# A change to a kernel

A Trainium2 kernel in raw Bass. Each change is traced through the code before it is run; then its result is given, and at the end why.

## The inputs

From the reference program:

~~~python
D_MODEL = 1024
BATCH = 1
SEQ = 2048
DEPTH = 1
D_MIX = D_MODEL
HEAD_DIM = 64
W_A = D_MIX // 4
W_B = D_MIX // 4
W_C = D_MIX - W_A - W_B
N_HEADS_A = W_A // HEAD_DIM
N_Q_HEADS = W_C // HEAD_DIM
GQA_GROUP = 4
N_KV_HEADS = N_Q_HEADS // GQA_GROUP
KV_W = N_KV_HEADS * HEAD_DIM
CHUNK = 128
CONV_WIDTH = 31
CONV_PAD = CONV_WIDTH // 2
WINDOW = 128
BLOCK = 128
N_BUCKETS = 32
MAX_DISTANCE = 128
LN_EPS = 1e-5
NEG_INF = -1e30
DEEPNORM_ALPHA = (2 * DEPTH) ** 0.25
DEEPNORM_BETA = (8 * DEPTH) ** -0.25
SPLITS = (W_A, W_A, W_A,
          W_B, W_B, W_B,
          W_C, KV_W, KV_W, W_C)
D_IN = 3 * W_A + 3 * W_B + 2 * W_C + 2 * KV_W
ATTN_WIDTH = 3 * D_MODEL // 4
N_ATTN_HEADS = ATTN_WIDTH // HEAD_DIM
CONV_WIDTH_2 = D_MODEL - ATTN_WIDTH
MIX_WIDTH = ATTN_WIDTH + CONV_WIDTH_2
IN_WIDTH = 4 * ATTN_WIDTH + 4 * CONV_WIDTH_2
CONV_K = 3
DILATED_PATTERNS = ((128, 1), (512, 4), (2048, 16))
ROPE_THETA = 10000.0
NORM_EPS = 1e-6
_drawn_inputs = setup_inputs
def setup_inputs(seed=0):
    out = dict(first_inputs(seed))
    for name, value in second_inputs(seed + 1).items():
        if name != "x":
            out[name + "_2"] = value
    return out
def setup_inputs(seed=0):
    import zlib
    import numpy as np
    out = dict(_drawn_inputs(seed))
    spreads = {}
    factors = {'gmlp_ln_g': 7.308,
     'gmlp_ln_b': 8.0,
     'b_spatial': 3.601,
     'conv_b': 8.0,
     'conv_ln_g': 6.17,
     'conv_ln_b': 8.0,
     'attn_sink': 64.0,
     'rel_bias': 3.238,
     'norm_pre_g_2': 3.735,
     'norm_post_g_2': 46.444}
    for name, (base, spread) in spreads.items():
        noise = np.random.default_rng([zlib.crc32(name.encode()), seed]).standard_normal(out[name].shape)
        drawn = base * np.exp(spread * noise) if base else spread * noise
        out[name] = __import__('jax').numpy.asarray(drawn.astype(out[name].dtype))
    for name, factor in factors.items():
        out[name] = (out[name] * factor).astype(out[name].dtype)
    return out
~~~

## The kernel

This version passes the check below. Parts that the changes do not touch are left out, as marked.

~~~python
import concourse.bass as bass
from concourse import mybir
F32 = mybir.dt.float32
FR = mybir.dt.float32r
FH = mybir.dt.float16
BF = mybir.dt.bfloat16
ALU = mybir.AluOpType
ACT = mybir.ActivationFunctionType
S, D = 2048, 1024
NT = S // 128
NEG = -1e30
LN_EPS = 1e-5
RMS_EPS = 1e-6
DEEPNORM = 2 ** 0.25
PATTERNS = (1, 4, 16)
PSCALE = 1024.0
# ... lines 17 to 35 left out
    def wait(self, *after):
        for sem, n in flat(after):
            if self.seen.get(sem, 0) < n:
                self.seen[sem] = n
                self.eng.wait_ge(sem.h, n)
    def do(self, fn, *after, sem=None, by=1):
        self.wait(*after)
        ins = fn(self.eng)
        if sem is None:
            return None
        ins.then_inc(sem.h, by)
        return sem.bump(by)
class Ring:
    def __init__(self, bufs, sems=None):
        self.bufs, self.sems = bufs, sems
        self.free = [[] for _ in bufs]
        self.i = -1
    def take(self):
        self.i = (self.i + 1) % len(self.bufs)
        free, self.free[self.i] = self.free[self.i], []
        return self.i, self.bufs[self.i], free
def two_block_program(nc, A, out, ctx, stack):
    pe, act, dve, pool, sp = (Queue(e) for e in (nc.tensor, nc.scalar, nc.vector, nc.gpsimd, nc.sync))
    queues = (pe, act, dve, pool, sp)
    sems = []
# ... lines 61 to 64 left out
    def scratch(name, shape, dt=F32):
        return nc.dram_tensor("scr_" + name, shape, dt, kind="Internal").ap()
    def f(ap):
        return ap.bitcast(F32)
    p_tr, p_mm, p_s, p_pt, p_o = (sem("pe_" + n) for n in ("tr", "mm", "s", "pt", "o"))
    a_ev, a_hi, a_ex, a_pt = (sem("act_" + n) for n in ("ev", "hi", "ex", "pt"))
    d_st, d_ev, d_lo, d_mx, d_nm, d_pt, d_cv = (sem("dve_" + n) for n in ("st", "ev", "lo", "mx", "nm", "pt", "cv"))
    g_pw, g_w, g_el = (sem("pool_" + n) for n in ("pw", "w", "el"))
    m_const = sem("dma_const")
    slot_sems = {}
    def slots(name, n):
        if name not in slot_sems:
            slot_sems[name] = [sem(f"dma_{name}{i}") for i in range(n)]
        return slot_sems[name]
    marked = {}
    def phase_end():
        new = [(s, s.n) for s in sems if s.n > marked.get(s, 0)]
# ... lines 82 to 85 left out
    def sb(name, shape, dt=F32, scope=ctx):
        return scope.enter_context(nc.sbuf_tensor(name, shape, dt))
    banks = [ctx.enter_context(nc.psum_tensor(f"bank{i}", [128, 512], F32)) for i in range(8)]
    bank_free = [[] for _ in range(8)]
    class Banks:
        def __init__(self, ids):
            self.ids, self.i = ids, -1
        def take(self):
            self.i = (self.i + 1) % len(self.ids)
            b = self.ids[self.i]
            free, bank_free[b] = bank_free[b], []
            return b, banks[b], free
    def copy_hi(q):
        return (lambda e, o, i: e.activation(o, i, ACT.Copy)) if q is act else (lambda e, o, i: e.tensor_copy(o, i))
    ident = sb("ident", [128, 128])
    sink = sb("sink", [128, 8])
# ... lines 102 to 113 left out
    for dst, src in (
        (ident[:], A["c_ident"]),
        (sink[:], A["attn_sink"].partition_broadcast(128).rearrange("p a h -> p (a h)")),
        (gT[:], A["ln_in_g"].rearrange("(t p) -> p t", p=128)),
        (bT[:], A["ln_in_b"].rearrange("(t p) -> p t", p=128)),
        (g2T[:], A["norm_pre_g_2"].rearrange("(t p) -> p t", p=128)),
# ... lines 120 to 191 left out
        def __init__(self, tag, scope, w, n=2, width=256):
# ... lines 193 to 196 left out
        def load(self, cols, hi=None, lo=None):
            i, raw, free = self.raw.take()
            at = 0
            for c, n in cols:
                t = sp.do(lambda e, raw=raw, at=at, c=c, n=n: e.dma_start(raw[:, :, at:at + n], self.w[:, :, c:c + n]),
                          free, sem=self.raw.sems[i], by=16)
                at += n
            j = None
            hfree = []
            if hi is None:
                j, hb, hfree = self.hi.take()
                hi, lo = hb[:], self.lo[j][:]
            t_h = pool.do(lambda e, raw=raw, hi=hi: e.tensor_copy(hi, raw[:]), t, hfree, sem=g_w)
            t_l = pool.do(lambda e, raw=raw, hi=hi, lo=lo: e.tensor_tensor(lo, raw[:], f(hi), ALU.subtract), t_h, sem=g_w)
            self.raw.free[i] = [t_l]
            return j, hi, lo, t_l
# ... lines 213 to 221 left out
    class Dense:
        def __init__(self, weights, xh, xl, bk):
            self.w, self.xh, self.xl, self.bk, self.loaded = weights, xh, xl, bk, []
        def load(self, chunk):
            self.loaded.append((chunk, self.w.load(chunk[0])))
        def group(self, chunk, w, g, ready=None):
            (cols, kind, evacuate), (j, wh, wl, t_w) = chunk, w
            xh, xl = self.xh, self.xl
            pe.wait(t_w, ready)
            steps = {"f": ("f0", "f1"), "n": ("n0", "n1"), "fv": ("f0", "v")}[kind]
            for step in steps:
                b, bank, bfree = self.bk.take()
                pe.wait(bfree)
                if step[0] == "f":
                    u = int(step[1])
                    fs, ss = slice(128 * u, 128 * u + 128), slice(512 * g, 512 * g + 512)
                    t = products(bank[:], lambda k: (wh[:, k, fs], wl[:, k, fs]), lambda k: (xh[:, k, ss], xl[:, k, ss]), 8, p_mm)
                    i = 4 * u + g
                elif step[0] == "n":
                    i = 2 * g + int(step[1])
                    for u in range(2):
                        ss = slice(256 * i + 128 * u, 256 * i + 128 * u + 128)
                        t = products(bank[:, 256 * u:256 * u + 256], lambda k: (xh[:, k, ss], xl[:, k, ss]),
                                     lambda k: (wh[:, k, :], wl[:, k, :]), 8, p_mm)
                else:
                    i = 4 + g
                    for u in range(4):
                        ss = slice(512 * g + 128 * u, 512 * g + 128 * u + 128)
                        t = products(bank[:, 128 * u:128 * u + 128], lambda k: (xh[:, k, ss], xl[:, k, ss]),
                                     lambda k: (wh[:, k, 128:256], wl[:, k, 128:256]), 8, p_mm)
                bank_free[b] = flat_list(evacuate(bank, i, t))
                self.w.hi.free[j] = [t]
        def run(self, chunks, then=None):
# ... lines 255 to 257 left out
            for n, c in enumerate(chunks):
                if n + 1 < len(order):
                    self.load(order[n + 1])
                chunk, w = self.loaded.pop(0)
# ... lines 262 to 264 left out
        def run_with_norm(self, norm, first, then):
            for c in first:
                self.load(c)
            norm.scale(0)
            for g in range(4):
# ... lines 270 to 279 stand in the diff
        def __init__(self, tag, scope, n=3, t=2):
            self.f = Ring([sb(f"{tag}s{i}", [128, 512], scope=scope) for i in range(n)], slots("sf", 4))
            self.h = Ring([sb(f"{tag}sh{i}", [128, 512], FR, scope=scope) for i in range(2)], slots("sh", 2))
            self.l = Ring([sb(f"{tag}sl{i}", [128, 512], FR, scope=scope) for i in range(2)], slots("sl", 2))
            self.t = Ring([sb(f"{tag}st{i}", [128, 512], scope=scope) for i in range(t)])
        def store(self, ring, i, buf, dst, src, after):
            t = sp.do(lambda e: e.dma_start(dst, src), after, sem=ring.sems[i], by=16)
# ... lines 287 to 289 left out
        def plain(self, dst_of, func, scale=1.0):
            def evacuate(bank, i, t):
                j, buf, free = self.f.take()
                t1 = act.do(lambda e: e.activation(buf[:], bank[:], func, scale=scale), t, free, sem=a_ev)
# ... lines 294 to 297 left out
        def silu2(self, dst_of):
            def evacuate(bank, i, t):
# ... lines 300 to 302 left out
                t2 = dve.do(lambda e: e.scalar_tensor_tensor(buf[:], tb[:], 1.0, bank[:], ALU.add, ALU.mult), t1, free, sem=d_ev)
# ... lines 304 to 308 left out
        def split(self, src, scale, t, hi_dst, lo_dst, shape=None):
# ... lines 310 to 344 left out
    qh, ql = scratch("qh", [512, S]), scratch("ql", [512, S])
    kh, kl = scratch("kh", [128, S]), scratch("kl", [128, S])
# ... lines 347 to 398 left out
                        t1 = act.do(lambda e: e.activation(ain[:, cols], bank[:], ACT.Copy, scale=0.5), t, conv_state["free"], sem=a_ev)
# ... lines 400 to 439 left out
    with stack() as s1:
# ... lines 441 to 458 left out
                def load(i, dst, src):
                    return sp.do(lambda e: e.dma_start(dst, src), sem=ld[i], by=16)
# ... lines 461 to 528 left out
        with stack() as sc:
            bias = sb("bias", [128, 8, 384], scope=sc)
            with stack() as s2:
# ... lines 532 to 543 left out
                t4 = pe.do(lambda e, bank=bank: e.matmul(bank[0:8, :], relb[:], oneh[:], start=True, stop=True), bfree, t1, t2, sem=p_mm)
                t5 = dve.do(lambda e, bank=bank: e.tensor_tensor(tt[:], bank[0:8, :], mrow[:], ALU.add), t4, t3, sem=d_ev)
                bank_free[b] = [t5]
                t6 = sp.do(lambda e: e.dma_start(toep, tt[:]), t5, sem=ld[3], by=16)
                for h in range(8):
                    src = bass.AP(toep.tensor, h * 512, [[1, 128], [1, 384]])
                    t7 = sp.do(lambda e, src=src, h=h: e.dma_start(brev[:, h, :], src), t6, sem=ld[4], by=16)
                for h in range(8):
                    b, bank, bfree = bk.take()
                    t8 = pe.do(lambda e, h=h, bank=bank: e.matmul(bank[:, 0:384], flip[:], brev[:, h, :], start=True, stop=True), bfree, t7, t_fl, sem=p_mm)
                    t9 = act.do(lambda e, h=h, bank=bank: e.activation(bias[:, h, :], bank[:, 0:384], ACT.Copy, scale=-1.0), t8, sem=a_ev)
                    bank_free[b] = [t9]
                phase_end()
            kT = [sb(f"kT{n}", [128, S], FR, scope=sc) for n in ("A", "B", "l")]
# ... lines 558 to 569 stand in the diff
            t_k = sp.do(lambda e: e.dma_start(f(kT[2][:]), kl), sem=ld[0], by=16)
# ... lines 571 to 642 stand in the diff
                                                      m_[:, 3, :].unsqueeze(2).to_broadcast([128, 8, 64]), ALU.mult), t4, t, sem=d_ev)
                bank_free[b] = [t5]
                mx.free[qs["mxi"]] = [t5]
                i, g, gfree = qs["gate"]
# ... lines 647 to 683 stand in the diff
            wl_ = sb(f"{tag}L", [128, 8, D], FR, scope=scope)
            raw = Ring([sb(f"{tag}R{i}", [128, 8, 256], scope=scope) for i in range(2)], slots("w", 2))
            wv = w.rearrange("(t p) n -> p t n", p=128)
            toks = []
            for c in range(4):
                i, r, free = raw.take()
                cs = slice(256 * c, 256 * c + 256)
                t = sp.do(lambda e, r=r, cs=cs: e.dma_start(r[:], wv[:, :, cs]), free, sem=raw.sems[i], by=16)
                t1 = act.do(lambda e, r=r, cs=cs: e.activation(wh_[:, :, cs], r[:], ACT.Copy), t, sem=a_hi)
                t2 = dve.do(lambda e, r=r, cs=cs: e.tensor_tensor(wl_[:, :, cs], r[:], f(wh_[:, :, cs]), ALU.subtract), t1, sem=d_lo)
# ... lines 694 to 745 left out
                    t_n = pool.do(lambda e, xb=xb: e.tensor_tensor(xb[:], xb[:], bc["pb"][:], ALU.add), t_n, sem=g_el)
# ... lines 747 to 751 left out
    k2h, k2l = scratch("k2h", [768, S]), scratch("k2l", [768, S])
    v23 = scratch("v23", [S, 12 * 192], BF)
    sg2 = scratch("sg2", [S, 768])
    c2h, c2l = scratch("c2h", [256, S]), scratch("c2l", [256, S])
    part = [[scratch(f"part{i}_{j}", [S, 132]) for j in range(6)] for i in range(3)]
    y2 = scratch("y2", [S, 768])
    with stack() as sc:
# ... lines 759 to 773 left out
        with stack() as s2:
            stg = Stage("s2", s2, n=0)
            cosT = sb("cosT", [128, S], scope=s2)
# ... lines 777 to 780 left out
            t_cs = sp.do(lambda e: e.dma_start(cosT[:], A["c_cos"]), sem=ld[0], by=16)
            t_cs = sp.do(lambda e: e.dma_start(sinT[:], A["c_sin"]), sem=ld[0], by=16)
            rbk = Banks([6, 7])
            rope_todo = []
            def rope_flush():
                while rope_todo:
                    (k, qb, t1, dh, dl, r, c) = rope_todo.pop(0)
                    rb, rbank, rfree = rbk.take()
                    t2 = pe.do(lambda e: e.matmul(rbank[:], rotm[:], qb[:], start=True, stop=True), t1, rfree, t_rot, sem=p_mm)
# ... lines 790 to 796 stand in the diff
            def rope_evac(dh, dl, r0, scale):
                def evacuate(bank, i, t):
                    r, c = r0 + 128 * (i // 4), 512 * (i % 4)
                    rope_flush()
                    k, qb, qfree = qf.take()
                    t1 = act.do(lambda e: e.activation(qb[:], bank[:], ACT.Copy, scale=scale), t, qfree, sem=a_ev)
# ... lines 803 to 815 left out
        with stack() as s2:
# ... lines 817 to 829 left out
                        state[i] = act.do(lambda e: e.activation(uin[:, cols], bank[:], ACT.Copy), t, cs["free"], sem=a_ev)
# ... lines 831 to 841 left out
            def bg_chunk(c):
                state = {}
                def evacuate(bank, i, t):
# ... lines 845 to 849 left out
                    k, tb, tfree = stg.t.take()
                    t1 = act.do(lambda e: e.activation(tb[:], bank[:], ACT.Tanh, scale=0.5), t, tfree, sem=a_ev)
                    t2 = dve.do(lambda e: e.scalar_tensor_tensor(tb[:], tb[:], 1.0, bank[:], ALU.add, ALU.mult), t1, sem=d_cv)
                    t3 = dve.do(lambda e: e.scalar_tensor_tensor(tb[:], tb[:], 0.5, acc[:, cols], ALU.mult, ALU.mult), t2, state[i - 4], sem=d_cv)
                    t4 = stg.split(tb[:], 1.0, t3, c2h[128 * c:128 * c + 128, cols], c2l[128 * c:128 * c + 128, cols])
# ... lines 855 to 858 left out
            gates = [([(G2 + 256 * c, 256)], "n", stg.silu2(nat(sg2, 256 * c))) for c in range(3)]
            chunks = [hc0, ([(B2, 128), (GC2, 128)], "f", bg_chunk(0)), gates[0],
                      ([(H2 + 128, 128), (C2 + 128, 128)], "f", hc_chunk(1)), ([(B2 + 128, 128), (GC2 + 128, 128)], "f", bg_chunk(1)),
                      *gates[1:]]
            mm.run(chunks)
            phase_end()
    with stack() as sc:
# ... lines 866 to 883 stand in the diff
                rows = slice(128 * j + 64 * hh, 128 * j + 64 * hh + 64)
                for r in range(2):
                    half = slice(64 * r, 64 * r + 64)
                    sp.do(lambda e: e.dma_start(f(buf[hh][half, :]), (q2h, q2l)[hh ^ r][rows, :]), free, sem=qk.sems[i], by=16)
                    sp.do(lambda e: e.dma_start(f(buf[2 + hh][half, :]), k2h[rows, :]), sem=qk.sems[i], by=16)
            t = sp.do(lambda e: e.dma_start(f(buf[4][:]), k2l[128 * j:128 * j + 128, :]), sem=qk.sems[i], by=16)
            return (i, buf, t)
        def rows_of(x, d, c, n):
            nb = NT // d
            v = x.rearrange("(b p r) c -> r p b c", p=128, r=d)
            if d == 16:
                yield slice(0, 16), x.rearrange("(p r) c -> p r c", r=16)[:, :, c:c + n]
            else:
                for r in range(d):
                    yield slice(r * nb, r * nb + nb), v[r][:, :, c:c + n]
        def load_values(j, d):
            i, buf, free = vr.take()
            for gs, view in rows_of(v23, d, 384 * j, 384):
                t = sp.do(lambda e: e.dma_start(buf[:, gs, :], view), free, sem=vr.sems[i], by=16)
            return (i, buf, t)
        def scores2(un):
            j, d, g, pair, val, o = un
            nb = NT // d
            r, b = g // nb, g % nb
            nk = 2 if b else 1
            w = 128 * nk
# ... lines 910 to 967 stand in the diff
                    pc = slice(w * hh + 128 * c, w * hh + 128 * c + 128)
                    for m, (a, part_) in enumerate(((ph, 0), (ph, 1), (ph, 2), (pl, 0), (pl, 1))):
                        vc = slice(192 * hh + 64 * part_, 192 * hh + 64 * part_ + 64)
                        first, last = c == 0 and m == 0, c == nk - 1 and m == 4
                        t = pe.do(lambda e: e.matmul(dst, a[:, pc], vt[:, v0 + c, vc], start=first, stop=last), sem=p_o if last and hh else None)
            pth.free[i] = [t]
            if g % 4 == 3:
                t5 = act.do(lambda e, buf=o["buf"]: e.activation(buf[:, g - 3:g + 1, 0:128], bank[:].rearrange("p (g c) -> p g c", g=4), ACT.Copy),
                            t, o["free"], sem=a_ev)
                bank_free[bnk] = [t5]
            if g == 15:
# ... lines 979 to 1046 stand in the diff
            oi, obuf, ofree = ob.take()
# ... lines 1048 to 1063 stand in the diff
        yn = Ring([sb(f"yn{i}", [128, 4, 768], scope=sc) for i in range(2)], slots("yn", 2))
        yt2 = Ring([[sb(f"y2t{n}{i}", [128, 8, 512], FR, scope=sc) for n in "hl"] for i in range(2)], slots("y2", 2))
        pg = sb("pg2", [128, D], scope=sc)
        xr = Ring([sb(f"x2r{i}", [128, D], scope=sc) for i in range(2)], slots("xr", 2))
        yo_ = Ring([sb(f"yo{i}", [128, D], scope=sc) for i in range(2)], slots("out", 2))
# ... lines 1069 to 1071 left out
        tbk, mbk = Banks([0, 1]), Banks([2, 3, 4, 5, 6, 7])
        def turn(g):
            i, yb, free = yn.take()
            t_y = sp.do(lambda e: e.dma_start(yb[:], y2[512 * g:512 * g + 512, :].rearrange("(t p) c -> p t c", p=128)), free, sem=yn.sems[i], by=16)
# ... lines 1076 to 1079 left out
            for k in range(6):
# ... lines 1081 to 1086 left out
                t2 = dve.do(lambda e, k=k, bank=bank: e.tensor_tensor(ytl[:, k, :], bank[:], f(yth[:, k, :]), ALU.subtract), t1, sem=d_lo)
# ... lines 1088 to 1166 left out
~~~

## The check

Each version is built for the chip and then run in the instruction-level simulator with its race detector on. The run must end, and the outputs must be finite and agree with the reference within bounds. A version can fail by a data race, a semaphore race, a deadlock, NaN or inf, wrong values, a read of memory that it has not written, or a refusal by the build. The simulator fills memory that was never written with NaN and refuses most reads of bytes that still belong to an earlier tile.

## Change 1, to the kernel above

~~~diff
--- before.py
+++ after.py
@@ -270,10 +270,12 @@
                 t = norm.turn(g, self.bk)
                 if g < 3:
                     norm.scale(g + 1)
-                for chunk, w in self.loaded[:2]:
-                    self.group(chunk, w, g, t)
+                pair = self.loaded[:2]
+                self.group(*pair[0], g, t)
+                if g == 3:
+                    self.load(then)
+                self.group(*pair[1], g, t)
             self.loaded = self.loaded[2:]
-            self.load(then)
     def flat_list(x):
         return list(flat(x if isinstance(x, list) else [x]))
     class Stage:
@@ -558,12 +560,12 @@
             vt = sb("vt", [128, NT, 2 * 192], BF, scope=sc)
             nsink = sb("nsink", [128, 8], scope=sc)
             qring = Ring([[sb(f"qT{n}{i}", [128, 4, 512], FR, scope=sc) for n in "AB"] for i in range(2)], slots("q", 2))
-            gring = Ring([sb(f"cg{i}", [128, 512], scope=sc) for i in range(2)], slots("cg", 2))
-            smr = Ring([sb(f"sm{i}", [128, 384], scope=sc) for i in range(4)])
-            pr = Ring([sb(f"pr{i}", [128, 384], scope=sc) for i in range(4)])
+            gring = Ring([sb(f"cg{i}", [128, 512], scope=sc) for i in range(3)], slots("cg", 3))
+            smr = Ring([sb(f"sm{i}", [128, 384], scope=sc) for i in range(3)])
+            pr = Ring([sb(f"pr{i}", [128, 384], scope=sc) for i in range(5)])
             pth = Ring([sb(f"pth{i}", [128, 384], FH, scope=sc) for i in range(4)])
             ptl = [sb(f"ptl{i}", [128, 384], FH, scope=sc) for i in range(4)]
-            mx = Ring([sb(f"mx{i}", [128, 5, 8], scope=sc) for i in range(2)])
+            mx = Ring([sb(f"mx{i}", [128, 5, 8], scope=sc) for i in range(3)])
             for g in range(2):
                 for r in range(2):
                     sp.do(lambda e: e.dma_start(f(kT[g][64 * r:64 * r + 64, :]), kh[64 * g:64 * g + 64, :]), sem=ld[0], by=16)
@@ -571,72 +573,75 @@
             t_v = sp.do(lambda e: e.dma_start(vt[:], v3.rearrange("(t p) c -> p t c", p=128)), sem=ld[1], by=16)
             t_ns = dve.do(lambda e: e.tensor_scalar(nsink[:], sink[:], -1.0, None, ALU.mult), sem=d_nm)
             sbk, tbk, obk = Banks([0, 1, 2, 3]), Banks([4, 5]), Banks([6, 7])
-            pend = []
-            qs = None
-            def scores(n, j, qs):
+            def scores(n, h, qs):
                 lo_t, hi_t = max(n - 1, 0), min(n + 2, NT)
                 w = 128 * (hi_t - lo_t)
                 off = 128 * (lo_t - n + 1)
-                qq, t_q = qs["buf"], qs["t"]
-                bs_ = [sbk.take() for _ in range(2)]
-                pe.wait(t_q, t_k, bs_[0][2], bs_[1][2])
+                hh, j = h // 4, h % 4
+                q, pp = qs["buf"][hh], slice(64 * hh, 64 * hh + 64)
+                b, bank, bfree = sbk.take()
+                pe.wait(qs["t"], t_k, bfree)
                 qc, kc = slice(128 * (n % 4), 128 * (n % 4) + 128), slice(128 * lo_t, 128 * lo_t + w)
-                ts = []
-                for hh in range(2):
-                    pp, bank = slice(64 * hh, 64 * hh + 64), bs_[hh][1]
-                    pe.do(lambda e: e.matmul(bank[:, 0:w], qq[hh][:, j, qc], kT[hh][:, kc], start=True, stop=False))
-                    ts.append(pe.do(lambda e: e.matmul(bank[:, 0:w], qq[hh][pp, j, qc], kT[2][pp, kc], start=False, stop=True), sem=p_s))
-                qs["last"] = ts[1]
+                pe.do(lambda e: e.matmul(bank[:, 0:w], q[:, j, qc], kT[hh][:, kc], start=True, stop=False))
+                t = pe.do(lambda e: e.matmul(bank[:, 0:w], q[pp, j, qc], kT[2][pp, kc], start=False, stop=True), sem=p_s)
+                qs["last"] = t
                 m_ = qs["mx"]
-                out_ = []
-                for hh in range(2):
-                    h = j + 4 * hh
-                    b, bank, _ = bs_[hh]
-                    i, sm, free = smr.take()
-                    t2 = dve.do(lambda e: e.tensor_tensor_reduce(
-                        sm[:, 0:w], bank[:, 0:w], bias[:, h, off:off + w], 1.0, nsink[:, h:h + 1], ALU.add, ALU.min, m_[:, 0, h:h + 1]),
-                        ts[hh], t_ns, free, qs["mxfree"], sem=d_mx)
-                    bank_free[b] = [t2]
-                    k, pb, pfree = pr.take()
-                    t4 = act.do(lambda e: e.activation(
-                        pb[:, 0:w], sm[:, 0:w], ACT.Exp, bias=m_[:, 0, h:h + 1], scale=-1.0, accum_out=m_[:, 2, h:h + 1]),
-                        t2, pfree, qs["mxfree"], sem=a_ex)
-                    smr.free[i] = [t4]
-                    out_.append((n, h, lo_t, hi_t, w, k, pb, t4, qs))
-                return out_
-            def weigh(n, h, lo_t, hi_t, w, k, pb, t4, qs):
+                i, sm, free = smr.take()
+                t2 = dve.do(lambda e: e.tensor_tensor_reduce(
+                    sm[:, 0:w], bank[:, 0:w], bias[:, h, off:off + w], 1.0, nsink[:, h:h + 1], ALU.add, ALU.min, m_[:, 0, h:h + 1]),
+                    t, t_ns, free, qs["mxfree"], sem=d_mx)
+                bank_free[b] = [t2]
+                return {"n": n, "h": h, "t0": lo_t, "nk": hi_t - lo_t, "w": w, "qs": qs, "sm": (i, sm), "t_sm": t2}
+            def exps(u):
+                w, h, qs, (i, sm) = u["w"], u["h"], u["qs"], u["sm"]
+                m_ = qs["mx"]
+                k, pb, pfree = pr.take()
+                t = act.do(lambda e: e.activation(
+                    pb[:, 0:w], sm[:, 0:w], ACT.Exp, bias=m_[:, 0, h:h + 1], scale=-1.0, accum_out=m_[:, 2, h:h + 1]),
+                    u["t_sm"], pfree, qs["mxfree"], sem=a_ex)
+                smr.free[i] = [t]
+                u["p"], u["t_p"] = (k, pb), t
+                if h == 7:
+                    qs["t_ex"] = t
+                    t1 = dve.do(lambda e: e.tensor_tensor(m_[:, 3, :], sink[:], m_[:, 0, :], ALU.add), u["t_sm"], sem=d_nm)
+                    qs["t_sink"] = act.do(lambda e: e.activation(m_[:, 4, :], m_[:, 3, :], ACT.Exp), t1, sem=a_ev)
+            def turn1(u):
+                w, (k, pb) = u["w"], u["p"]
                 b, bank, bfree = tbk.take()
-                pe.wait(bfree, t4)
-                for c in range(hi_t - lo_t):
-                    t = pe.do(lambda e, c=c, bank=bank: e.transpose(bank[:, 128 * c:128 * c + 128], pb[:, 128 * c:128 * c + 128], ident[:]),
-                              sem=p_pt if c == hi_t - lo_t - 1 else None)
+                pe.wait(bfree, u["t_p"])
+                for c in range(u["nk"]):
+                    t = pe.do(lambda e: e.transpose(bank[:, 128 * c:128 * c + 128], pb[:, 128 * c:128 * c + 128], ident[:]),
+                              sem=p_pt if c == u["nk"] - 1 else None)
                 pr.free[k] = [t]
                 i, ph, pfree = pth.take()
+                u["t_h"] = act.do(lambda e: e.activation(ph[:, 0:w], bank[:, 0:w], ACT.Copy, scale=PSCALE), t, pfree, sem=a_pt)
+                u["ph"], u["tb"] = (i, ph), (b, bank)
+            def rest1(u):
+                w, (i, ph), (b, bank) = u["w"], u["ph"], u["tb"]
                 pl = ptl[i]
-                t1 = act.do(lambda e: e.activation(ph[:, 0:w], bank[:, 0:w], ACT.Copy, scale=PSCALE), t, pfree, sem=a_pt)
-                t2 = dve.do(lambda e: e.scalar_tensor_tensor(pl[:, 0:w], bank[:, 0:w], PSCALE, ph[:, 0:w], ALU.mult, ALU.subtract), t1, sem=d_pt)
-                bank_free[b] = [t2]
-                return (n, h, lo_t, hi_t, i, ph, pl, t1, t2, qs)
-            def gather(n, h, lo_t, hi_t, i, ph, pl, t1, t2, qs):
+                u["t_l"] = dve.do(lambda e: e.scalar_tensor_tensor(pl[:, 0:w], bank[:, 0:w], PSCALE, ph[:, 0:w], ALU.mult, ALU.subtract),
+                                  u["t_h"], sem=d_pt)
+                bank_free[b] = [u["t_l"]]
+            def gather(u):
+                h, qs, (i, ph) = u["h"], u["qs"], u["ph"]
+                pl = ptl[i]
+                if h == 0:
+                    qs["obank"] = obk.take()
                 dst = qs["obank"][1][:, 64 * h:64 * h + 64]
-                pe.wait(t1, t2, t_v, qs["obank"][2])
-                for c in range(hi_t - lo_t):
+                pe.wait(u["t_h"], u["t_l"], t_v, qs["obank"][2])
+                for c in range(u["nk"]):
                     pc = slice(128 * c, 128 * c + 128)
                     for m, (a, part) in enumerate(((ph, 0), (ph, 1), (ph, 2), (pl, 0), (pl, 1))):
                         v0 = 192 * (h // 4) + 64 * part
-                        last = c == hi_t - lo_t - 1 and m == 4
-                        t = pe.do(lambda e: e.matmul(dst, a[:, pc], vt[:, lo_t + c, v0:v0 + 64], start=(c == 0 and m == 0), stop=last),
+                        last = c == u["nk"] - 1 and m == 4
+                        t = pe.do(lambda e: e.matmul(dst, a[:, pc], vt[:, u["t0"] + c, v0:v0 + 64], start=(c == 0 and m == 0), stop=last),
                                   sem=p_o if last else None)
                 pth.free[i] = [t]
-                qs["heads"] += 1
-                if qs["heads"] == 8:
-                    finish(n, t, qs)
+                if h == 7:
+                    finish(u["n"], t, qs)
             def finish(n, t, qs):
                 m_, b, bank = qs["mx"], *qs["obank"][:2]
-                t_ex = (a_ex, qs["ex"])
-                t1 = dve.do(lambda e: e.tensor_tensor(m_[:, 3, :], sink[:], m_[:, 0, :], ALU.add), sem=d_nm)
-                t2 = act.do(lambda e: e.activation(m_[:, 4, :], m_[:, 3, :], ACT.Exp), t1, sem=a_ev)
-                t3 = dve.do(lambda e: e.tensor_tensor(m_[:, 2, :], m_[:, 2, :], m_[:, 4, :], ALU.add), t2, t_ex, sem=d_nm)
+                t3 = dve.do(lambda e: e.tensor_tensor(m_[:, 2, :], m_[:, 2, :], m_[:, 4, :], ALU.add), qs["t_sink"], qs["t_ex"], sem=d_nm)
                 t4 = dve.do(lambda e: e.reciprocal(m_[:, 3, :], m_[:, 2, :]), t3, sem=d_nm)
                 yv = Y[:, n, 512:1024].rearrange("p (h d) -> p h d", h=8)
                 t5 = dve.do(lambda e: e.tensor_tensor(yv, bank[:].rearrange("p (h d) -> p h d", h=8),
@@ -647,37 +652,44 @@
                 t6 = dve.do(lambda e: e.scalar_tensor_tensor(Y[:, n, 512:1024], Y[:, n, 512:1024], 0.5 / PSCALE, g[:], ALU.mult, ALU.mult),
                             t5, qs["t_gate"], sem=d_ev)
                 gring.free[i] = [t6]
-            stage1, stage2 = [], []
+            flight = []
             def step(new):
-                nonlocal stage1, stage2
-                for u_ in stage2:
-                    gather(*u_)
-                stage2 = [weigh(*u_) for u_ in stage1]
-                stage1 = new
-            qbuf = None
+                flight.insert(0, scores(*new) if new else None)
+                old = flight[3] if len(flight) > 3 else None
+                if old:
+                    turn1(old)
+                if flight[0]:
+                    exps(flight[0])
+                if old:
+                    rest1(old)
+                if len(flight) > 5:
+                    done = flight.pop()
+                    if done:
+                        gather(done)
+            def load_queries(g):
+                i, buf, free = qring.take()
+                cols = slice(512 * g, 512 * g + 512)
+                for hh in range(2):
+                    for r in range(2):
+                        src = (qh, ql)[hh ^ r][:, cols].rearrange("(j h p) s -> h p j s", h=2, p=64)[hh]
+                        t_q = sp.do(lambda e: e.dma_start(f(buf[hh][64 * r:64 * r + 64, :, :]), src), free, sem=qring.sems[i], by=16)
+                return (i, buf, t_q)
+            next_q = load_queries(0)
             for n in range(NT):
                 if n % 4 == 0:
-                    if qbuf is not None:
-                        qring.free[qbuf[0]] = [last_s]
-                    i, buf, free = qring.take()
-                    cols = slice(512 * (n // 4), 512 * (n // 4) + 512)
-                    for hh in range(2):
-                        for r in range(2):
-                            src = (qh, ql)[hh ^ r][:, cols].rearrange("(j h p) s -> h p j s", h=2, p=64)[hh]
-                            t_q = sp.do(lambda e: e.dma_start(f(buf[hh][64 * r:64 * r + 64, :, :]), src), free, sem=qring.sems[i], by=16)
-                    qbuf = (i, buf, t_q)
+                    qbuf = next_q
+                if n % 4 == 1 and n < 13:
+                    next_q = load_queries(n // 4 + 1)
                 mi, m_, mfree = mx.take()
                 gi = gring.take()
                 t_gate = sp.do(lambda e, n=n, g=gi[1]: e.dma_start(g[:], scg[128 * n:128 * n + 128, :]), gi[2], sem=gring.sems[gi[0]], by=16)
-                qs = {"buf": qbuf[1], "t": qbuf[2], "mx": m_, "mxi": mi, "mxfree": mfree, "gate": gi, "t_gate": t_gate,
-                      "obank": obk.take(), "heads": 0}
-                for j in range(4):
-                    new = scores(n, j, qs)
-                    qs["ex"] = a_ex.n
-                    step(new)
-                last_s = qs["last"]
-            step([])
-            step([])
+                qs = {"buf": qbuf[1], "t": qbuf[2], "mx": m_, "mxi": mi, "mxfree": mfree, "gate": gi, "t_gate": t_gate}
+                for h in range(8):
+                    step((n, h, qs))
+                if n % 4 == 3:
+                    qring.free[qbuf[0]] = [qs["last"]]
+            for _ in range(5):
+                step(None)
             phase_end()
         def split_weights(tag, scope, w):
             wh_ = sb(f"{tag}H", [128, 8, D], FR, scope=scope)
@@ -790,7 +802,7 @@
                     m, tb, tfree = stg.t.take()
                     t3 = dve.do(lambda e: e.tensor_tensor(tb[:], rbank[:], sinT[:, c:c + 512], ALU.mult), t2, tfree, t_cs, sem=d_ev)
                     bank_free[rb] = [t3]
-                    t4 = pool.do(lambda e: e.tensor_tensor(qb[:], qb[:], cosT[:, c:c + 512], ALU.mult), t2, t_cs, sem=g_el)
+                    t4 = dve.do(lambda e: e.tensor_tensor(qb[:], qb[:], cosT[:, c:c + 512], ALU.mult), t2, t_cs, sem=d_ev)
                     t5 = dve.do(lambda e: e.tensor_tensor(qb[:], qb[:], tb[:], ALU.add), t3, t4, sem=d_ev)
                     stg.t.free[m] = [t5]
                     qf.free[k] = [stg.split(qb[:], 1.0, t5, dh[r:r + 128, c:c + 512], dl[r:r + 128, c:c + 512])]
@@ -866,18 +878,19 @@
         qk = Ring([[sb(f"qk{n}{i}", [128, S], FR, scope=sc) for n in ("qA", "qB", "kA", "kB", "kl")] for i in range(2)], slots("qk", 2))
         vr = Ring([sb(f"v2{i}", [128, 16, 384], BF, scope=sc) for i in range(2)], slots("v2", 2))
         ob = Ring([sb(f"ob{i}", [128, 16, 132], scope=sc) for i in range(2)], slots("ob", 2))
-        smr = Ring([sb(f"s2m{i}", [128, 256], scope=sc) for i in range(4)])
-        pr = Ring([sb(f"p2r{i}", [128, 2, 256], scope=sc) for i in range(2)])
-        pth = Ring([sb(f"p2h{i}", [128, 512], FH, scope=sc) for i in range(2)])
-        ptl = [sb(f"p2l{i}", [128, 512], FH, scope=sc) for i in range(2)]
-        cm = Ring([sb("cm", [128, 8, 3, 132], scope=sc)], slots("cm", 1))
-        gt = Ring([sb("gt", [128, 8, 128], scope=sc)], slots("gt", 1))
+        smr = Ring([sb(f"s2m{i}", [128, 2, 256], scope=sc) for i in range(3)])
+        pr = Ring([sb(f"p2r{i}", [128, 2, 256], scope=sc) for i in range(5)])
+        pth = Ring([sb(f"p2h{i}", [128, 512], FH, scope=sc) for i in range(4)])
+        ptl = [sb(f"p2l{i}", [128, 512], FH, scope=sc) for i in range(4)]
+        cm = Ring([sb(f"cm{i}", [128, 8, 3, 132], scope=sc) for i in range(2)], slots("cm", 2))
+        gt = Ring([sb(f"gt{i}", [128, 8, 128], scope=sc) for i in range(2)], slots("gt", 2))
         sm4 = sb("sm4", [128, 4, 8, 2], scope=sc)
         ct = sb("ct", [128, 3, 8, 2], scope=sc)
         mask2 = sb("mask2", [128, 256], scope=sc)
         t_mask = sp.do(lambda e: e.dma_start(mask2[:], A["c_mask2"]), sem=ld[0], by=16)
         yo = slots("yo", 1)
-        sbk, tbk, obk = Banks([0, 1, 2, 3]), Banks([4, 5]), Banks([6, 7])
+        tbk, obk = Banks([4, 5]), Banks([6, 7])
+        sslot = Ring([[banks[2 * (i // 2) + hh][:, 256 * (i % 2):256 * (i % 2) + 256] for hh in range(2)] for i in range(4)])
         def load_pair(j):
             i, buf, free = qk.take()
             for hh in range(2):
@@ -910,58 +923,60 @@
             qi, buf, t_q = pair
             q0, k0 = r + d * 128 * b, r + d * 128 * (b - nk + 1)
             qc, kc = slice(q0, q0 + d * 127 + 1, d), slice(k0, k0 + d * (w - 1) + 1, d)
-            bs_ = [sbk.take() for _ in range(2)]
-            pe.wait(t_q, bs_[0][2], bs_[1][2])
-            ts = []
+            k, slot, bfree = sslot.take()
+            pe.wait(t_q, bfree)
             for hh in range(2):
-                pp, bank = slice(64 * hh, 64 * hh + 64), bs_[hh][1]
-                pe.do(lambda e: e.matmul(bank[:, 0:w], buf[hh][:, qc], buf[2 + hh][:, kc], start=True, stop=False))
-                ts.append(pe.do(lambda e: e.matmul(bank[:, 0:w], buf[hh][pp, qc], buf[4][pp, kc], start=False, stop=True), sem=p_s))
-            o["last_s"] = ts[1]
-            t2s = []
-            sms = []
+                pp, dst = slice(64 * hh, 64 * hh + 64), slot[hh][:, 0:w]
+                pe.do(lambda e: e.matmul(dst, buf[hh][:, qc], buf[2 + hh][:, kc], start=True, stop=False))
+                t = pe.do(lambda e: e.matmul(dst, buf[hh][pp, qc], buf[4][pp, kc], start=False, stop=True), sem=p_s if hh else None)
+            o["last_s"] = t
+            i, sm, free = smr.take()
             for hh in range(2):
-                bnk, bank, _ = bs_[hh]
-                i, sm, free = smr.take()
                 t2 = dve.do(lambda e: e.tensor_tensor_reduce(
-                    sm[:, 0:w], bank[:, 0:w], mask2[:, 256 - w:256], 1.0, -NEG, ALU.add, ALU.min, o["buf"][:, g, 128 + hh:129 + hh]),
-                    ts[hh], free, o["free"], t_mask, sem=d_mx)
-                bank_free[bnk] = [t2]
-                t2s.append(t2)
-                sms.append((i, sm))
+                    sm[:, hh, 0:w], slot[hh][:, 0:w], mask2[:, 256 - w:256], 1.0, -NEG, ALU.add, ALU.min,
+                    o["buf"][:, g, 128 + hh:129 + hh]), t, free, o["free"], t_mask, sem=d_mx)
+            sslot.free[k] = [t2]
+            return {"un": un, "nk": nk, "w": w, "sm": (i, sm), "t_sm": t2}
+        def exps2(u):
+            g, o = u["un"][2], u["un"][5]
+            i, sm = u["sm"]
             k, pb, pfree = pr.take()
+            w = u["w"]
             for hh in range(2):
-                i, sm = sms[hh]
-                t4 = act.do(lambda e: e.activation(
-                    pb[:, hh, 0:w], sm[:, 0:w], ACT.Exp, bias=o["buf"][:, g, 128 + hh:129 + hh], scale=-1.0,
-                    accum_out=o["buf"][:, g, 130 + hh:131 + hh]),
-                    t2s[hh], pfree, o["free"], sem=a_ex)
-                smr.free[i] = [t4]
-            return (un, nk, w, k, pb, t4)
-        def weigh2(un, nk, w, k, pb, t4):
+                t = act.do(lambda e: e.activation(
+                    pb[:, hh, 0:w], sm[:, hh, 0:w], ACT.Exp, bias=o["buf"][:, g, 128 + hh:129 + hh], scale=-1.0,
+                    accum_out=o["buf"][:, g, 130 + hh:131 + hh]), u["t_sm"], pfree, o["free"], sem=a_ex)
+            smr.free[i] = [t]
+            u["p"], u["t_p"] = (k, pb), t
+        def turn2(u):
+            nk, w = u["nk"], u["w"]
+            k, pb = u["p"]
             b, bank, bfree = tbk.take()
-            pe.wait(bfree, t4)
+            pe.wait(bfree, u["t_p"])
             for hh in range(2):
                 for c in range(nk):
-                    t = pe.do(lambda e, c=c, hh=hh: e.transpose(bank[:, w * hh + 128 * c:w * hh + 128 * c + 128],
-                                                               pb[:, hh, 128 * c:128 * c + 128], ident[:]),
+                    t = pe.do(lambda e: e.transpose(bank[:, w * hh + 128 * c:w * hh + 128 * c + 128], pb[:, hh, 128 * c:128 * c + 128], ident[:]),
                               sem=p_pt if (hh, c) == (1, nk - 1) else None)
             pr.free[k] = [t]
             i, ph, pfree = pth.take()
+            u["t_h"] = act.do(lambda e: e.activation(ph[:, 0:2 * w], bank[:, 0:2 * w], ACT.Copy, scale=PSCALE), t, pfree, sem=a_pt)
+            u["ph"], u["tb"] = (i, ph), (b, bank)
+        def rest2(u):
+            w, (i, ph), (b, bank) = u["w"], u["ph"], u["tb"]
             pl = ptl[i]
-            t1 = act.do(lambda e: e.activation(ph[:, 0:2 * w], bank[:, 0:2 * w], ACT.Copy, scale=PSCALE), t, pfree, sem=a_pt)
-            t2 = dve.do(lambda e: e.scalar_tensor_tensor(pl[:, 0:2 * w], bank[:, 0:2 * w], PSCALE, ph[:, 0:2 * w], ALU.mult, ALU.subtract), t1, sem=d_pt)
-            bank_free[b] = [t2]
-            return (un, nk, w, i, ph, pl, t2)
-        def gather2(un, nk, w, i, ph, pl, t2):
-            j, d, g, pair, val, o = un
+            u["t_l"] = dve.do(lambda e: e.scalar_tensor_tensor(pl[:, 0:2 * w], bank[:, 0:2 * w], PSCALE, ph[:, 0:2 * w], ALU.mult, ALU.subtract),
+                              u["t_h"], sem=d_pt)
+            bank_free[b] = [u["t_l"]]
+        def gather2(u):
+            j, d, g, pair, val, o = u["un"]
+            nk, w, (i, ph) = u["nk"], u["w"], u["ph"]
+            pl = ptl[i]
             vi, vt, t_v = val
-            b0 = (g % (NT // d)) - nk + 1
-            v0 = (g // (NT // d)) * (NT // d) + b0
+            v0 = (g // (NT // d)) * (NT // d) + (g % (NT // d)) - nk + 1
             if g % 4 == 0:
                 o["obank"] = obk.take()
             bnk, bank, bfree = o["obank"]
-            pe.wait(t2, t_v, bfree)
+            pe.wait(u["t_h"], u["t_l"], t_v, bfree)
             for hh in range(2):
                 dst = bank[:, 128 * (g % 4) + 64 * hh:128 * (g % 4) + 64 * hh + 64]
                 for c in range(nk):
@@ -979,68 +994,83 @@
                 vr.free[vi] = [t]
                 toks = []
                 for gs, view in rows_of(part[PATTERNS.index(d)][j], d, 0, 132):
-                    toks.append(sp.do(lambda e, gs=gs, view=view, buf=o["buf"]: e.dma_start(view, buf[:, gs, :]), t5, (d_mx, d_mx.n), (a_ex, a_ex.n),
-                                      sem=ob.sems[o["i"]], by=16))
+                    toks.append(sp.do(lambda e: e.dma_start(view, o["buf"][:, gs, :]), t5, (d_mx, d_mx.n), (a_ex, a_ex.n), sem=ob.sems[o["i"]], by=16))
                 ob.free[o["i"]] = [toks[-1]]
                 pair_done[j].append(toks[-1])
                 if d == 16:
                     qk.free[pair[0]] = [o["last_s"]]
-                    combine(j)
+                    combining.extend([combine(j, 0), combine(j, 1)])
         pair_done = [[] for _ in range(6)]
-        def combine(j):
-            for half in range(2):
-                combine_half(j, half)
-        def combine_half(j, half):
-            if True:
-                i, c, free = cm.take()
-                rows = slice(1024 * half, 1024 * half + 1024)
-                for n in range(3):
-                    t_c = sp.do(lambda e, n=n: e.dma_start(c[:, :, n, :], part[n][j][rows, :].rearrange("(t p) c -> p t c", p=128)),
-                                free, pair_done[j], sem=cm.sems[i], by=16)
-                k, g, gfree = gt.take()
-                t_g = sp.do(lambda e: e.dma_start(g[:], sg2[rows, 128 * j:128 * j + 128].rearrange("(t p) c -> p t c", p=128)),
-                            gfree, sem=gt.sems[k], by=16)
-                m = [c[:, :, n, 128:130] for n in range(3)]
-                den = [c[:, :, n, 130:132] for n in range(3)]
-                M, E = sm4[:, 3], [sm4[:, n] for n in range(3)]
-                t = dve.do(lambda e: e.tensor_tensor(M, m[0], m[1], ALU.min), t_c, combine_free, sem=d_st)
-                t = dve.do(lambda e: e.tensor_tensor(M, M, m[2], ALU.min), t, sem=d_st)
-                for n in range(3):
-                    t1 = dve.do(lambda e, n=n: e.tensor_tensor(E[n], M, m[n], ALU.subtract), t, sem=d_st)
-                t = act.do(lambda e: e.activation(sm4[:, 0:3], sm4[:, 0:3], ACT.Exp), t1, sem=a_ev)
-                for n in range(3):
-                    t1 = dve.do(lambda e, n=n: e.tensor_tensor(ct[:, n], E[n], den[n], ALU.mult), t, combine_free, sem=d_st)
-                t = dve.do(lambda e: e.tensor_tensor(M, ct[:, 0], ct[:, 1], ALU.add), t1, sem=d_st)
-                t = dve.do(lambda e: e.tensor_tensor(M, M, ct[:, 2], ALU.add), t, sem=d_st)
-                t = dve.do(lambda e: e.reciprocal(M, M), t, sem=d_st)
-                for n in range(3):
-                    t1 = dve.do(lambda e, n=n: e.tensor_tensor(ct[:, n], E[n], M, ALU.mult), t, sem=d_st)
-                tm = []
-                for n in range(3):
-                    N = c[:, :, n, 0:128].rearrange("p t (h d) -> p t h d", h=2)
-                    for hh in range(2):
-                        tm.append(pool.do(lambda e, N=N, n=n, hh=hh: e.tensor_tensor(
-                            N[:, :, hh, :], N[:, :, hh, :], ct[:, n, :, hh:hh + 1].to_broadcast([128, 8, 64]), ALU.mult), t1, sem=g_el))
-                O = [c[:, :, n, 0:128] for n in range(3)]
-                t = pool.do(lambda e: e.tensor_tensor(O[0], O[0], O[1], ALU.add), tm, sem=g_el)
-                t = pool.do(lambda e: e.tensor_tensor(O[0], O[0], O[2], ALU.add), t, sem=g_el)
-                t = dve.do(lambda e: e.scalar_tensor_tensor(g[:], O[0], 0.5 / PSCALE, g[:], ALU.mult, ALU.mult), t, t_g, sem=d_ev)
-                combine_free[:] = [t, tm]
-                cm.free[i] = [t]
-                gt.free[k] = [sp.do(lambda e: e.dma_start(y2[rows, 128 * j:128 * j + 128].rearrange("(t p) c -> p t c", p=128), g[:]),
-                                    t, sem=yo[0], by=16)]
+        combining = []
+        def combine(j, half):
+            i, c, free = cm.take()
+            rows = slice(1024 * half, 1024 * half + 1024)
+            for n in range(3):
+                t_c = sp.do(lambda e: e.dma_start(c[:, :, n, :], part[n][j][rows, :].rearrange("(t p) c -> p t c", p=128)),
+                            free, pair_done[j], sem=cm.sems[i], by=16)
+            k, g, gfree = gt.take()
+            t_g = sp.do(lambda e: e.dma_start(g[:], sg2[rows, 128 * j:128 * j + 128].rearrange("(t p) c -> p t c", p=128)),
+                        gfree, sem=gt.sems[k], by=16)
+            m = [c[:, :, n, 128:130] for n in range(3)]
+            den = [c[:, :, n, 130:132] for n in range(3)]
+            M, E = sm4[:, 3], [sm4[:, n] for n in range(3)]
+            for _ in range(4):
+                yield
+            t = dve.do(lambda e: e.tensor_tensor(M, m[0], m[1], ALU.min), t_c, combine_free, sem=d_st)
+            t = dve.do(lambda e: e.tensor_tensor(M, M, m[2], ALU.min), t, sem=d_st)
+            for n in range(3):
+                t1 = dve.do(lambda e: e.tensor_tensor(E[n], M, m[n], ALU.subtract), t, sem=d_st)
+            yield
+            t = act.do(lambda e: e.activation(sm4[:, 0:3], sm4[:, 0:3], ACT.Exp), t1, sem=a_ev)
+            yield
+            for n in range(3):
+                t1 = dve.do(lambda e: e.tensor_tensor(ct[:, n], E[n], den[n], ALU.mult), t, combine_free, sem=d_st)
+            t = dve.do(lambda e: e.tensor_tensor(M, ct[:, 0], ct[:, 1], ALU.add), t1, sem=d_st)
+            t = dve.do(lambda e: e.tensor_tensor(M, M, ct[:, 2], ALU.add), t, sem=d_st)
+            t = dve.do(lambda e: e.reciprocal(M, M), t, sem=d_st)
+            t = dve.do(lambda e: e.tensor_scalar(M, M, 0.5 / PSCALE, None, ALU.mult), t, sem=d_st)
+            for n in range(3):
+                t1 = dve.do(lambda e: e.tensor_tensor(ct[:, n], E[n], M, ALU.mult), t, sem=d_st)
+            yield
+            tm = []
+            for n in range(3):
+                N = c[:, :, n, 0:128].rearrange("p t (h d) -> p t h d", h=2)
+                for hh in range(2):
+                    tm.append(pool.do(lambda e: e.tensor_tensor(
+                        N[:, :, hh, :], N[:, :, hh, :], ct[:, n, :, hh:hh + 1].to_broadcast([128, 8, 64]), ALU.mult), t1, sem=g_el))
+            O = [c[:, :, n, 0:128] for n in range(3)]
+            t = pool.do(lambda e: e.tensor_tensor(O[0], O[0], O[1], ALU.add), tm, sem=g_el)
+            t = pool.do(lambda e: e.tensor_tensor(O[0], O[0], O[2], ALU.add), t, sem=g_el)
+            t = pool.do(lambda e: e.tensor_tensor(g[:], O[0], g[:], ALU.mult), t, t_g, sem=g_el)
+            combine_free[:] = [t]
+            cm.free[i] = [t]
+            for _ in range(8):
+                yield
+            gt.free[k] = [sp.do(lambda e: e.dma_start(y2[rows, 128 * j:128 * j + 128].rearrange("(t p) c -> p t c", p=128), g[:]),
+                                t, sem=yo[0], by=16)]
         combine_free = []
-        units = []
-        for j in range(6):
-            for d in PATTERNS:
-                units.append((j, d))
-        st1, st2 = [], []
+        def combine_on():
+            if combining:
+                try:
+                    next(combining[0])
+                except StopIteration:
+                    combining.pop(0)
+        flight = []
         def step2(new):
-            nonlocal st1, st2
-            for u_ in st2:
-                gather2(*u_)
-            st2 = [weigh2(*u_) for u_ in st1]
-            st1 = new
+            flight.insert(0, scores2(new) if new else None)
+            old = flight[3] if len(flight) > 3 else None
+            if old:
+                turn2(old)
+            if flight[0]:
+                exps2(flight[0])
+            if old:
+                rest2(old)
+            if len(flight) > 5:
+                done = flight.pop()
+                if done:
+                    gather2(done)
+            combine_on()
+        units = [(j, d) for j in range(6) for d in PATTERNS]
         pair = load_pair(0)
         val = load_values(0, 1)
         for n, (j, d) in enumerate(units):
@@ -1048,16 +1078,18 @@
             o = {"i": oi, "buf": obuf, "free": ofree}
             nxt = None
             for g in range(16):
-                step2([scores2((j, d, g, pair, val, o))])
-                if g == 3 and n + 1 < len(units):
+                step2((j, d, g, pair, val, o))
+                if g == 6 and n + 1 < len(units):
                     nxt = load_values(*units[n + 1])
-                if g == 3 and d == 1 and j + 1 < 6:
+                if g == 6 and d == 1 and j + 1 < 6:
                     next_pair = load_pair(j + 1)
             val = nxt
             if d == 16 and j + 1 < 6:
                 pair = next_pair
-        step2([])
-        step2([])
+        for _ in range(5):
+            step2(None)
+        while combining:
+            combine_on()
         phase_end()
     with stack() as sc:
         wh_, wl_, t_w = split_weights("wp", sc, A["w_out_2"])
~~~

### Trace

1. The hunks in order.
   - `run_with_norm`: `self.load(then)` moves between the two groups at g = 3. It touches the `hi`/`lo` weight ring.
   - First attention: the `cg` ring goes 2 to 3 with `slots("cg", 3)`, `smr` 4 to 3, `pr` 4 to 5, `mx` 2 to 3.
   - First attention body: one head per unit, a six-deep `flight`, the sink exponent moved into `exps`, `obk.take()` moved into `gather`, queries prefetched.
   - Rope: the cosine product moves from Pool to DVE, with `d_ev`.
   - Second attention: larger rings; `cm` and `gt` get two buffers; scores use `sslot`, half-bank slots over banks 0 to 3.
   - `scores2`, `exps2`, `turn2`, `rest2`, `gather2`: the same six-deep flight.
   - `combine` becomes a generator, with its last product on Pool and the `y2` store delayed, still on `yo[0]`.
   - The driver loop: prefetch at g == 6, then five drain steps and a drain of `combining`.

2. Does the early `load(then)` overwrite weights in use? With two hi slots, `first` holds both. At g = 3 `group(*pair[0], ...)` sets `self.w.hi.free[j] = [t]`, t being its last `p_mm` count, and only then does `load` take that slot, with Pool waiting on `hfree`. `pair` was captured before the append, and `self.loaded[2:]` leaves exactly `then`. This closes.

3. First attention, slot lifetimes at step k. `scores(k)` takes `smr[k%3]`, and `exps(k)` frees it in the same step. `pr[k%5]` is freed by `turn1` at step k+3, before its retake at k+5. `pth` is taken at k+3, freed by `gather` at k+5, and retaken for unit k+4 at step k+7. The two `tbk` banks: unit k's `rest1` sets `bank_free` at k+3, and the retake is at k+5. Every recycled buffer therefore has its token recorded.

4. Is the statistics tile ordered? At h = 7 the DVE add waits `u["t_sm"]`, the last of the eight reductions on an in-order queue. ACT waits `t1`. `finish` waits `qs["t_sink"]` and `qs["t_ex"]` before adding into `m_[:, 2, :]`; `t_ex` is the last `a_ex` of the eight. The reciprocal overwrites row 3 after ACT read it, through `t_sink`. For tile reuse, DVE and ACT both wait `mxfree` at h = 0. `finish(n)` runs at step 8n+12, well before the take at 8(n+3). It closes.

5. Queries: n = 1 loads group 1 into slot 1, free. n = 5 loads group 2 into slot 0, whose free was set at n = 3. n = 9 loads group 3 after n = 7 freed slot 1. n = 13 loads none. The output bank is taken at h = 0 and released by `t5` in `finish`. Fine.

6. Rope: `t4` on DVE waits `t2`, the PE read of `qb`, and `t_cs`. `t5` waits `t3` and `t4`, covering the DVE read-after-write. All operands are SBUF fp32. Closed.

7. Second attention space, in bytes per partition: qk 81920, vr 24576, ob 16896, smr 6144, pr 10240, pth and ptl 8192, cm 25344, gt 8192, small tiles 1472. The sum is 182976. About 208 KiB is about 212,800, leaving about 29,800 for the persistent tiles, some of which are declared in omitted lines. The printed ones (`ident`, `sink`) are small, so no refusal is shown.

8. Score slots. `sslot` entry 0 is banks 0 and 1, columns 0:256. Entry 1 is banks 0 and 1, columns 256:512. Entries 2 and 3 are the same halves of banks 2 and 3. Does anything hold PE's write of unit 1 off DVE's read of unit 0?
   - Unit 0: PE waits `t_q`, writes banks 0 and 1 and increments `p_s`. DVE waits `t` and reads `slot[hh][:, 0:w]` in banks 0 and 1.
   - Unit 1: `pe.wait(t_q, bfree)` has `bfree = []`. PE starts writing columns 256:384 or 256:512 of banks 0 and 1.
   - Between them, `turn2` is not reached until `len(flight) > 3`, so PE waits for nothing from DVE.

9. A middle trip: unit 21 takes slot 1, with `bfree` being the DVE token of unit 17. The prior PE work is `turn2(17)` and `gather2(15)`, whose waits cover ACT's exponents of unit 17 and DVE's `rest2` of unit 15. `rest2(15)` is emitted in step 18, before the reductions of units 19 and 20. The DVE reduction of unit 20 in slot 0, also banks 0 and 1, is not covered. All 128 partitions are used on both sides. The Trainium skill's page on PSUM says that two engines on one bank and quadrant at once raise `PSUM_COLLISION` even at disjoint columns, and that the guard must go by bank, not by address. Here the guard goes by half bank. The removed `sbk.take()` gave each score a whole bank. This is an unordered bank conflict.

10. Do accumulation bits also break? PE finishes unit 0's pair of matmuls in each bank before unit 1's `start=True` clears that bank, and DVE reads data, not bits. The values themselves do not suffer from the clearing.

11. Prefetch: `gather2` of the previous unit's g = 15 falls in the step with g = 4, setting `vr.free` and, at d = 16, `qk.free`. The loads at g == 6 follow, so those tokens exist.

12. `combine`: one generator runs at a time. `combine_free` holds the last Pool token, which follows all `tm`. `sm4` and `ct` are rewritten only after it. `cm.free[i]` is the same token. These hold.

13. The `yo[0]` semaphore now serves two `gt` slots. Combine 0 stores from slot 0 (count 16) and combine 1 from slot 1 (count 32). SP issues the second without a direct wait for the first, since slot 1's `gfree` is empty. The Trainium skill's DMA page warns that two DMAs in flight sharing a semaphore can fill such a count together. With the former single `gt` buffer, the wait stood between the stores. This is a second doubt, of the semaphore kind, first reached in pair j = 1's combine.

14. Deadlock: each wait names a token of an instruction already emitted, and the final `while combining` drains the stores. No cycle appears.

15. Ranking: the bank conflict of step 8 arises at the second unit of the second attention, where PE issues unit 1 directly behind unit 0 while DVE starts on unit 0. The semaphore doubt of step 13 comes dozens of units later. The forecast is a data race in PSUM, with the semaphore race next in line if bank sharing at disjoint columns were not reported.

Verdict before the run: it fails with a data race (chance of passing: 6 in 100).

### Result

The version failed with a data race.

~~~text
PsumBankConflict: PSUM bank conflict (core 0): DVE READ(bank0) and the earlier PE WRITE(bank0) both use PSUM bank 0, partitions 0-31, and nothing orders them: the earlier instruction is PE instruction #11514 and engine DVE is only synchronized with PE instructions through #11513.
Prior Instruction I-18795 :  PE Matmult out=[dt.float32@bank0_set+256:[[512, 128], [1, 256]]] in=[dt.float32r@qkkA0_set:[[2048, 128], [1, 256]], dt.float32r@qkqA0_set+128:[[2048, 128], [1, 128]]] start_tensor_calc=True stop_tensor_calc=False tile_size=(128, 128) tile_position=(0, 0) 
Current Instruction I-18790 : DVE TENSOR_TENSOR_REDUCE_ADD_MIN wait:S[dma_ld0]>=224 out=[dt.float32@s2m0_set:[[512, 128], [1, 128]], dt.float32@ob0_set+128:[[2112, 128], [1, 1]]] in=[dt.float32@bank0_set:[[512, 128], [1, 128]], dt.float32@mask2_set+128:[[256, 128], [1, 128]], 1000000000000000000000000000000, 1] isa_opcode=174 verify=True op_name=TENSOR_TENSOR_REDUCE_ADD_MIN rd1_en=True subdim=0 shape=CustomDveShape.TTSS imm2=0.0 row=1 perf_max=0 stateful=False 
~~~

## Trying a fix

Step 8 found it: PE instruction #11514, I-18795, writes `bank0_set+256` while DVE I-18790, synchronized only through #11513, reads bank 0's first 128 columns. One bank per `sslot` entry supplies ownership and keeps four slots. Step 13's shared `yo[0]` is mended too, through `gt.sems[k]`.

~~~diff
--- before.py
+++ after.py
@@ -891,5 +891,5 @@
         yo = slots("yo", 1)
         tbk, obk = Banks([4, 5]), Banks([6, 7])
-        sslot = Ring([[banks[2 * (i // 2) + hh][:, 256 * (i % 2):256 * (i % 2) + 256] for hh in range(2)] for i in range(4)])
+        sslot = Ring([[banks[i][:, 256 * hh:256 * hh + 256] for hh in range(2)] for i in range(4)])
         def load_pair(j):
             i, buf, free = qk.take()
@@ -1048,5 +1048,5 @@
                 yield
             gt.free[k] = [sp.do(lambda e: e.dma_start(y2[rows, 128 * j:128 * j + 128].rearrange("(t p) c -> p t c", p=128), g[:]),
-                                t, sem=yo[0], by=16)]
+                                t, sem=gt.sems[k], by=16)]
         combine_free = []
         def combine_on():
~~~

PE finishes both heads before `p_s` lets DVE read their bank, and `sslot.free` holds PE until both reductions end. The second head's `start=True` clears only bits of a finished group. On `gt.sems[k]`, load, Pool product, store and next load wait in turn. Space is unchanged, and `yo` merely goes unused. The remaining risk is a later fault in the deeper flight or in `combine`, not reached before. Chance of passing: 88 in 100.

The patched version failed with a data race.

~~~text
PsumBankConflict: PSUM bank conflict (core 0): PE WRITE(bank0) and the earlier PE WRITE(bank0) both use PSUM bank 0, partitions 0-31, and nothing orders them: the earlier instruction is PE instruction #11511 and engine PE is only synchronized with PE instructions through #11509. PSUM collision: two Tensor Engine matmuls from different row tiles (stationary operands at SBUF partitions 0 and 64, tiling mode 64x128) write the same PSUM bank quadrant (partitions 0-127 and 0-127) without ordering. The PE array runs different row tiles of one tiling mode concurrently; on trn2 this is NRT error 1004 (PSUM_COLLISION) at 4 or more fp32 columns per matmul and silently wrong sums at 1-2 columns. Order the two with a semaphore wait, or put them on different banks. (neuron-cc's scheduler fences such pairs, in a pass concourse does not run; Tile serializes the accesses to each PSUM bank.)
[cut]
~~~

### A second try, on top of the first

The first fault is gone, but the first patch fell short: one bank per slot put both heads' row tiles into one bank. Unit 0 issues four matmuls, #11510 to #11513. #11511 is head 0's low product, with its stationary operand on partitions 0 to 63 by `pp`; #11513 is head 1's, on partitions 64 to 127. Both now write bank 0, nothing waits between them, and PE is synchronized only through #11509. Queue order does not suffice for different row tiles of one tiling mode, as the message says. The repair must give each head its own bank and each unit both whole banks until DVE has read them. Two slots over banks 0 to 3 do so without a PE wait inside a unit. Nothing after the cut is relied on.

~~~diff
--- before.py
+++ after.py
@@ -891,5 +891,5 @@
         yo = slots("yo", 1)
         tbk, obk = Banks([4, 5]), Banks([6, 7])
-        sslot = Ring([[banks[i][:, 256 * hh:256 * hh + 256] for hh in range(2)] for i in range(4)])
+        sslot = Ring([[banks[2 * i + hh][:, 0:256] for hh in range(2)] for i in range(2)])
         def load_pair(j):
             i, buf, free = qk.take()
~~~

Head 0 uses banks 0 and 2, head 1 banks 1 and 3, so here different row tiles of one tiling mode never share a bank. Unit k+2 waits for both reductions of unit k through `sslot.free`, which keeps PE off DVE's bank. Those reductions are emitted earlier, so no cycle arises, and the six-deep flight stays. Two score slots replace four. The untested `combine` and its `gt.sems[k]` store remain the main risk. Chance of passing: 89 in 100.

The patched version passed the check.

The run confirms that whole score banks, one per head, clear both bank conflicts in the simulator; the patched version was not run on a chip. The patch cures them and gives up two of the four score slots, while the six-deep flight stays. The move of the `y2` store to `gt.sems[k]` passed along with it, but no run tested that hunk alone, so no run shows its need. It leaves `yo` unused. The second try's "must" is stricter than the rule: the message also allows a semaphore wait between the two row tiles on one bank.

## Why change 1 failed

The guard on PSUM must go by bank and quadrant. The Trainium skill's PSUM page says that two engines on one bank and quadrant collide even at disjoint columns, and a chip then gives `PSUM_COLLISION`, status 1004 and wrong reads. The same page forbids different row tiles to write one bank at the same time; queue order is no guard between those of one tiling mode.

Before the change, each unit called `sbk.take()` twice. Each head so had a whole bank, and `bank_free` held its next writer until DVE had read it. That kept both rules. Change 1 broke only the rule for two engines, since it still gave the two heads different banks; the first try broke the rule for row tiles.

The trace in hindsight. The forecast was right. Step 8 decided it and named the very pair in the message: unit 1's write to bank 0 against DVE's read of unit 0. Step 9's middle trip recounts correctly, as does step 7's sum of 182976 bytes. Step 10 looks at the bits of two units' groups of the same head in one bank; in the second attention the row tiles became a question only when the first try put both heads into one bank. Step 2 leans on left-out lines for the ring depth and for `first`, and step 6 for the dtype of `qb`.

The runs settle the bank conflicts. As for step 13, the patched version stores on `gt.sems[k]`. The move is sound in any case.

To carry over. When a change splits PSUM banks into column slots with separate free tokens, check that the writer of one half waits for the other engine's read of the other half wherever the two share a quadrant, because the guard must go by bank and quadrant, not by column. When a repair packs two heads into one bank, check also that their matmuls do not use different row tiles of one tiling mode, or that a wait or an explicit drain orders those that do.
